# A change to a kernel

A Trainium2 kernel in Tile. Each change is traced through the code before it is run; then its result is given, and at the end why.

## The inputs

From the reference program:

~~~python
D_MODEL = 1024
BATCH = 1
SEQ = 512
DEPTH = 1
SB_HEADS = 8
SB_HEAD_DIM = 64
SB_WIDTH = SB_HEADS * SB_HEAD_DIM
SB_BLOCK = 128
POOL_WINDOWS = (2, 4, 8, 16)
POOL_GROUPS = 4
POOL_GROUP_DIM = 64
POOL_WIDTH = POOL_GROUPS * POOL_GROUP_DIM
GM_GROUPS = 4
GM_GROUP_DIM = 64
GM_WIDTH = GM_GROUPS * GM_GROUP_DIM
GM_CHUNK = 128
N_BRANCH = 3
D_FF = 4 * D_MODEL
RMS_EPS = 1e-6
IN_SIZES = (SB_WIDTH, SB_WIDTH, SB_WIDTH, POOL_WIDTH, GM_WIDTH, GM_WIDTH, N_BRANCH * D_MODEL)
D_IN = sum(IN_SIZES)
IN_SPLITS = tuple(int(s) for s in np.cumsum(IN_SIZES)[:-1])
kernel_name = "hybrid_stickbreak_pool_gmlp_block"
_drawn_inputs = setup_inputs
def setup_inputs(seed: int = 0) -> dict:
    key = jax.random.key(seed)
    ks = jax.random.split(key, 18)
    def nrm(k, shape, scale):
        return jax.random.normal(k, shape, jnp.float32) * scale
    def gain(k, shape):
        return 1.0 + 0.05 * jax.random.normal(k, shape, jnp.float32)
    return {
        "x": nrm(ks[0], (BATCH, SEQ, D_MODEL), 1.0),
        "w_in": nrm(ks[1], (DEPTH, D_MODEL, D_IN), D_MODEL ** -0.5),
        "w_pool": nrm(ks[2], (DEPTH, POOL_GROUPS, POOL_GROUP_DIM, POOL_GROUP_DIM), POOL_GROUP_DIM ** -0.5),
        "pool_scale": gain(ks[3], (DEPTH, POOL_WIDTH)),
        "gm_gain": gain(ks[4], (DEPTH, GM_WIDTH)),
        "w_spatial": nrm(ks[5], (DEPTH, GM_GROUPS, GM_CHUNK, GM_CHUNK), GM_CHUNK ** -0.5),
        "b_spatial": gain(ks[6], (DEPTH, GM_GROUPS, GM_CHUNK)),
        "w_br_sb": nrm(ks[7], (DEPTH, SB_WIDTH, D_MODEL), SB_WIDTH ** -0.5),
        "w_br_pool": nrm(ks[8], (DEPTH, POOL_WIDTH, D_MODEL), POOL_WIDTH ** -0.5),
        "w_br_gm": nrm(ks[9], (DEPTH, GM_WIDTH, D_MODEL), GM_WIDTH ** -0.5),
        "w_out": nrm(ks[10], (DEPTH, D_MODEL, D_MODEL), D_MODEL ** -0.5),
        "g_mix_pre": gain(ks[11], (DEPTH, D_MODEL)),
        "g_mix_post": gain(ks[12], (DEPTH, D_MODEL)),
        "g_ff_pre": gain(ks[13], (DEPTH, D_MODEL)),
        "g_ff_post": gain(ks[14], (DEPTH, D_MODEL)),
        "w_ff_in": nrm(ks[15], (DEPTH, D_MODEL, D_FF), D_MODEL ** -0.5),
        "w_ff_out": nrm(ks[16], (DEPTH, D_FF, D_MODEL), D_FF ** -0.5),
    }
def setup_inputs(seed=0):
    import zlib
    import numpy as np
    out = dict(_drawn_inputs(seed))
    spreads = {}
    factors = {'gm_gain': 4.758, 'b_spatial': 3.078}
    for name, (base, spread) in spreads.items():
        noise = np.random.default_rng([zlib.crc32(name.encode()), seed]).standard_normal(out[name].shape)
        drawn = base * np.exp(spread * noise) if base else spread * noise
        out[name] = __import__('jax').numpy.asarray(drawn.astype(out[name].dtype))
    for name, factor in factors.items():
        out[name] = (out[name] * factor).astype(out[name].dtype)
    return out
~~~

## The kernel

This version passes the check below.

~~~python
from contextlib import ExitStack
from itertools import chain
import concourse.bass as bass
import concourse.tile as tile
from concourse import mybir
from concourse._compat import with_exitstack
from concourse.masks import make_identity
F32 = mybir.dt.float32
F32R = mybir.dt.float32r
BF16 = mybir.dt.bfloat16
I32 = mybir.dt.int32
AF = mybir.ActivationFunctionType
ALU = mybir.AluOpType
PSUM = bass.MemoryType.PSUM
P = 128
T = 512
D = 1024
NT = T // P
KD = D // P
HEADS = 8
DH = 64
FF = 4096
EPS = 1e-6
GELU_C = 0.044715
GELU_S = 1.5957691216057308
C_Q, C_K, C_V, C_P, C_U, C_GV, C_G = 0, 512, 1024, 1536, 1792, 2048, 2304
CHUNK = 1024
AHEAD = 3
ORDERED = True
NO_SYNC = mybir.DependencyInfo(mybir.DependencyClass.NoSync, mybir.DependencyReason.DATA)
RAW, HL = 3, 6
FILLS = (2, 1, 2, 6)
WARM = 13
V_ORDER = [("x", 0), ("w",), (0, 0), ("x", 1), ("w",), (0, 1), (1, 0), (1, 1), ("w",), (0, 2), (1, 2),
           ("x", 2), (2, 0), (2, 1), (2, 2), ("w",), (0, 3), (1, 3), (2, 3), ("x", 3), (3, 0), (3, 1),
           (3, 2), (3, 3)]
@with_exitstack
def trunk_layer(ctx: ExitStack, tc: tile.TileContext, x, w_in, w_pool, pool_scale, gm_gain,
                w_spatial, b_spatial, w_br_sb, w_br_pool, w_br_gm, w_out, g_mix_pre,
                g_mix_post, g_ff_pre, g_ff_post, w_ff_in, w_ff_out, out):
    nc = tc.nc
    x2 = x[0]
    o2 = out[0]
    cst = ctx.enter_context(tc.tile_pool(name="cst", bufs=1))
    wp = ctx.enter_context(tc.tile_pool(name="wp", bufs=1))
    sb = ctx.enter_context(tc.tile_pool(name="sb", bufs=1))
    sm = ctx.enter_context(tc.tile_pool(name="sm", bufs=4))
    RINGS = {"main": 18, "out": 16, "tmp": 12, "nb": 2, "be": 2, "a": 4}
    def slot(ring, name, dt=F32):
        return sb.tile([P, T], dt, name=name, tag=ring, bufs=RINGS[ring])
    last = []
    def pe(op, *args, **kw):
        i = op(*args, **kw).ins
        if ORDERED and last:
            tc.add_manual_dep(i, last[0].name, NO_SYNC, reason="order of the program")
        last[:] = [i]
    w_in_k = w_in[0].rearrange("(k p) n -> p k n", p=P)
    w_out_k = w_out[0].rearrange("(k p) n -> p k n", p=P)
    ff_in_k = w_ff_in[0].rearrange("(k p) n -> p k n", p=P)
    ff_out_k = w_ff_out[0].rearrange("(k p) n -> p k n", p=P)
    br_sb_k = w_br_sb[0].rearrange("(k p) n -> p k n", p=P)
    br_pool_k = w_br_pool[0].rearrange("(k p) n -> p k n", p=P)
    br_gm_k = w_br_gm[0].rearrange("(k p) n -> p k n", p=P)
    plan = []
    def plan_cols(w, c0, n=256):
        first = len(plan)
        for k in range(0, w.shape[1], CHUNK // n):
            plan.append([w[:, k:k + CHUNK // n, c0:c0 + n]])
        return range(first, len(plan))
    use = {}
    use["v"] = plan_cols(w_in_k, C_V, 512)
    def plan_qk(hp):
        for n, w0 in (("q", C_Q), ("k", C_K)):
            plan.append([w_in_k[:, :, w0 + hp * P:w0 + hp * P + P]])
            use[n, hp] = range(len(plan) - 1, len(plan))
    plan_qk(0)
    plan_qk(1)
    use["u"] = plan_cols(w_in_k, C_U)
    plan_qk(2)
    use["gv"] = plan_cols(w_in_k, C_GV)
    plan_qk(3)
    use["p"] = plan_cols(w_in_k, C_P)
    PARTS = 2
    def plan_part(dd):
        for b in (1, 2):
            use["g", b, dd] = plan_cols(w_in_k, C_G + b * D + dd * 256)
        use["br", dd] = range(len(plan), len(plan) + 1)
        plan.append([br_pool_k[:, :, dd * 256:dd * 256 + 256],
                     br_gm_k[:, :, dd * 256:dd * 256 + 256]])
    for dd in range(PARTS):
        plan_part(dd)
    for dd in range(KD // 2):
        if dd >= PARTS:
            plan_part(dd)
        use["g", 0, dd] = plan_cols(w_in_k, C_G + dd * 256)
        use["sb", dd] = range(len(plan), len(plan) + 1)
        plan.append([br_sb_k[:, :, dd * 256:dd * 256 + 256]])
    for hf in range(2):
        use["wo", hf] = plan_cols(w_out_k, hf * 512, 512)
    NB = 4
    FT = FF // P // NB
    for b in range(NB):
        for f in range(0, FT, 2):
            use["f1", b, f] = plan_cols(ff_in_k, (b * FT + f) * P)
        for hf in range(2):
            use["f2", b, hf] = plan_cols(ff_out_k[:, b * FT:(b + 1) * FT, :], hf * 512, 512)
    loaded, made = [], []
    def load_chunk():
        raw = wp.tile([P, CHUNK], F32, name="raw", bufs=RAW)
        at = 0
        for v in plan[len(loaded)]:
            _, a, b = v.shape
            nc.sync.dma_start(raw[:, at:at + a * b].rearrange("p (a b) -> p a b", a=a), v)
            at += a * b
        loaded.append(raw)
    def split_chunk():
        raw = loaded[len(made)]
        hi = wp.tile([P, CHUNK], F32R, name="whi", bufs=HL)
        lo = wp.tile([P, CHUNK], F32R, name="wlo", bufs=HL)
        nc.scalar.copy(hi, raw)
        nc.vector.tensor_sub(lo, raw, hi.bitcast(F32))
        at = 0
        outs = []
        for v in plan[len(made)]:
            _, a, b = v.shape
            outs.append(tuple(t[:, at:at + a * b].rearrange("p (a b) -> p a b", a=a)
                              for t in (hi, lo)))
            at += a * b
        made.append(outs)
        if len(loaded) < len(plan):
            load_chunk()
    class Weights:
        def __init__(self, key, part=0, keep=True):
            self.chunks, self.part, self.keep = use[key], part, keep
            self.tiles = [(i, k) for i in self.chunks
                          for k in range(plan[i][part].shape[1])]
        def __len__(self):
            return len(self.tiles)
        def __getitem__(self, k):
            i, j = self.tiles[k]
            live = self.chunks.start if self.keep else i
            while len(made) < min(len(plan), i + 1 + AHEAD, live + HL):
                split_chunk()
            h, l = made[i][self.part]
            return h[:, j, :], l[:, j, :]
    def split(src, hi, lo, scale=None):
        if scale is None:
            nc.scalar.copy(hi, src)
            nc.vector.tensor_sub(lo, src, hi.bitcast(F32))
        else:
            nc.scalar.activation(hi, src, AF.Copy, scale=scale)
            nc.vector.scalar_tensor_tensor(lo, src, scale, hi.bitcast(F32), ALU.mult,
                                           ALU.subtract)
    def mm3(ps, left, right, first, last):
        (lh, ll), (rh, rl) = left, right
        pe(nc.tensor.matmul, ps, lhsT=lh, rhs=rh, start=first, stop=False)
        pe(nc.tensor.matmul, ps, lhsT=lh, rhs=rl, start=False, stop=False)
        pe(nc.tensor.matmul, ps, lhsT=ll, rhs=rh, start=False, stop=last)
    def cut(pair, s):
        return pair[0][:, s], pair[1][:, s]
    def rstd(ssq, n, name):
        v = sm.tile([P, 1], F32, name=name + "v")
        nc.vector.tensor_scalar(v, ssq, 1.0 / n, EPS, ALU.mult, ALU.add)
        r = sm.tile([P, 1], F32, name=name + "r")
        nc.gpsimd.tensor_tensor(r, v, mhalf, ALU.pow)
        return r
    def rstd2(two, name):
        s = sm.tile([P, 1], F32, name=name + "s")
        nc.vector.tensor_add(s, two[:, 0:1], two[:, 1:2])
        return rstd(s, D, name)
    def square_sum(src, acc):
        nc.scalar.activation(slot("tmp", "junk"), src, AF.Square, accum_out=acc)
    def norm(xt, gain):
        two = sm.tile([P, 2], F32, name="n2")
        for g in range(2):
            square_sum(xt[g], two[:, g:g + 1])
        r = rstd2(two, "n")
        hn = []
        for g in range(2):
            hn.append(slot("tmp", "hn"))
            nc.vector.scalar_tensor_tensor(hn[g], xt[g], r, gain[g], ALU.mult, ALU.mult)
        return hn
    def transpose_to(hn, hT, t, banks):
        for g in range(2):
            pt = banks(g).rearrange("p (j t) -> p j t", j=4)
            for j in range(4):
                pe(nc.tensor.transpose, pt[:, j, :], hn[g][:, j * P:(j + 1) * P], ident)
            ks, ts_ = slice(4 * g, 4 * g + 4), slice(t * P, (t + 1) * P)
            split(pt, hT[0][:, ks, ts_], hT[1][:, ks, ts_])
    def load_x(t, ring):
        xt = [slot(ring, "xt") for _ in range(2)]
        for g in range(2):
            nc.sync.dma_start(xt[g], x2[t * P:(t + 1) * P, g * T:(g + 1) * T])
        return xt
    def bcast_row(src, tiles):
        for g, t in enumerate(tiles):
            n = t.shape[1]
            nc.sync.dma_start(
                t, src[g * n:(g + 1) * n].rearrange("(o n) -> o n", o=1).broadcast_to([P, n]))
        return tiles
    psum = ctx.enter_context(tc.tile_pool(name="psum", bufs=1, space=PSUM))
    def bank(tag, name, dt=F32):
        return psum.tile([P, T], dt, name=name, tag=tag,
                         bufs={"mm": 3, "z": 2, "tr": 2, "av": 1}[tag])
    xts = [load_x(0, "out")]
    grow = [slot("nb", "grow") for _ in range(2)]
    for g in range(2):
        nc.vector.memset(grow[g], 0.0)
        nc.sync.dma_start(grow[g][:1, :], g_mix_pre[:, g * T:(g + 1) * T])
    load_chunk()
    load_chunk()
    xts.append(load_x(1, "out"))
    load_chunk()
    xts.append(load_x(2, "out"))
    xts.append(load_x(3, "out"))
    warm = slot("a", "warm").bitcast(BF16)[:, :T]
    nc.vector.memset(warm, 0.0)
    wps = bank("av", "warm")
    for _ in range(WARM):
        pe(nc.tensor.matmul, wps, lhsT=warm[:, :P], rhs=warm, start=True, stop=True)
    ident = cst.tile([P, P], F32, name="ident")
    make_identity(nc, ident)
    mhalf = cst.tile([P, 1], F32, name="mhalf")
    nc.gpsimd.memset(mhalf, -0.5)
    ones = slot("be", "ones")[:, :P]
    nc.vector.memset(ones, 1.0)
    zeros = cst.tile([P, 1], F32, name="zeros")
    nc.gpsimd.memset(zeros, 0.0)
    def act_pair():
        return tuple(sb.tile([P, KD, T], F32R, name=f"hT{n}", tag=f"hT{n}", bufs=1)
                     for n in range(2))
    if True:
        gpre = [bank("tr", "gpre") for _ in range(2)]
        for g in range(2):
            pe(nc.tensor.matmul, gpre[g], lhsT=ones, rhs=grow[g], start=True, stop=True)
        hT = act_pair()
        def h_at(k, ts_=slice(0, T)):
            return hT[0][:, k, ts_], hT[1][:, k, ts_]
        wv = Weights("v")
        vT = [None] * NT
        psv = [None] * NT
        def v_part(t, c):
            if c == 0:
                psv[t] = bank("mm", "psv")
            for k in range(2 * c, 2 * c + 2):
                mm3(psv[t], h_at(k, slice(t * P, (t + 1) * P)), wv[k], k == 0, k == KD - 1)
            if c == len(use["v"]) - 1:
                vT[t] = [slot("main", "v", F32R).rearrange("p (h a d) -> p h a d", h=4, a=2)
                         for _ in range(2)]
                for g in range(2):
                    split(psv[t][:, g * 256:(g + 1) * 256].rearrange("p (h d) -> p h d", h=4),
                          vT[t][g][:, :, 0, :], vT[t][g][:, :, 1, :])
        def norm_tile(t):
            transpose_to(norm(xts[t], gpre), hT, t, lambda g: bank("z", "trx"))
        for step in V_ORDER:
            if step[0] == "x":
                norm_tile(step[1])
            elif step[0] == "w":
                split_chunk()
            else:
                v_part(*step)
        def proj(wk, c):
            ps = bank("mm", "psc")
            for k in range(KD):
                mm3(ps, cut(wk[k], slice(c, c + P)), h_at(k), k == 0, k == KD - 1)
                yield
            return ps
        oT = [None] * 4
        qk = [None] * 4
        HALF = (slice(0, DH), slice(DH, P))
        def qk_pair(hp):
            up, dn = HALF
            ps = yield from proj(Weights(("q", hp)), 0)
            xq = [slot("main", "xq", F32R) for _ in range(2)]
            ql = slot("tmp", "ql", F32R)
            nc.scalar.copy(xq[0], ps)
            nc.vector.tensor_sub(ql, ps, xq[0].bitcast(F32))
            nc.scalar.copy(xq[1][dn, :], ps[dn, :])
            nc.scalar.copy(xq[0][dn, :], ql[up, :])
            nc.scalar.copy(xq[1][up, :], ql[dn, :])
            ps = yield from proj(Weights(("k", hp)), 0)
            kh = [slot("main", "kh", F32R) for _ in range(2)]
            kl = slot("main", "kl", F32R)
            nc.scalar.copy(kh[0], ps)
            nc.vector.tensor_sub(kl, ps, kh[0].bitcast(F32))
            nc.scalar.copy(kh[1][up, :], ps[dn, :])
            nc.scalar.copy(kh[1][dn, :], ps[dn, :])
            nc.scalar.copy(kh[0][dn, :], ps[up, :])
            qk[hp] = xq, kh, kl
        def stick_scores(hp, i):
            xq, kh, kl = qk[hp]
            n = (i + 1) * P
            tsl = slice(i * P, n)
            zs = [bank("z", "z") for _ in range(2)]
            for j in range(2):
                pe(nc.tensor.matmul, zs[j][:, :n], lhsT=xq[j][:, tsl], rhs=kh[j][:, :n], start=True,
                                 stop=False)
            for j in range(2):
                pe(nc.tensor.matmul, zs[j][:, :n], lhsT=xq[j][HALF[j], tsl], rhs=kl[HALF[j], :n],
                                 start=False, stop=True)
            res = []
            for j in range(2):
                nb, be = slot("nb", "nb"), slot("be", "be")
                nc.scalar.activation(nb[:, :n], zs[j][:, :n], AF.Sigmoid, scale=-0.125)
                nc.scalar.activation(be[:, :n], zs[j][:, :n], AF.Sigmoid, scale=0.125)
                for tile_, fill in ((nb, 1.0), (be, 0.0)):
                    nc.gpsimd.affine_select(tile_[:, n - P:n], tile_[:, n - P:n], [[-1, P]],
                                            ALU.is_ge, fill, base=-1, channel_multiplier=1)
                nc.vector.tensor_tensor_scan(nb[:, :n][:, ::-1], nb[:, :n][:, ::-1],
                                             zeros.broadcast_to([P, n]), 1.0, ALU.mult, ALU.add)
                nc.vector.tensor_mul(be[:, :n - 1], be[:, :n - 1], nb[:, 1:n])
                res.append(be)
            return res
        def stick_transpose(i, be):
            pt = bank("tr", "pt").rearrange("p (s t) -> p s t", s=NT)
            for s in range(i + 1):
                pe(nc.tensor.transpose, pt[:, s, :], be[:, s * P:(s + 1) * P], ident)
            parts = []
            for s0 in range(0, i + 1, 2):
                s1 = min(s0 + 2, i + 1)
                a = slot("a", "a", F32R).rearrange("p (s a t) -> p s a t", s=2, a=2)
                split(pt[:, s0:s1, :], a[:, :s1 - s0, 0, :], a[:, :s1 - s0, 1, :])
                parts.append(a)
            return parts
        def stick_values(hp, i, parts, of):
            av = bank("av", "av").rearrange("p (j a t) -> p j a t", j=2, a=2)
            for j in range(2):
                hd = 2 * hp + j
                for s in range(i + 1):
                    vv = vT[s][hd // 4][:, hd % 4, :, :].rearrange("p a d -> p (a d)")
                    pe(nc.tensor.matmul, av[:, j, :, :], lhsT=vv, rhs=parts[j][s // 2][:, s % 2, :, :],
                                     start=s == 0, stop=s == i)
            low = slot("tmp", "low")[:DH, :2 * P].rearrange("p (j t) -> p j t", j=2)
            nc.scalar.copy(low, av[DH:P, :, 0, :])
            nc.vector.tensor_add(low, av[0:DH, :, 0, :], low)
            for j in range(2):
                nc.vector.tensor_add(of[HALF[j], i * P:(i + 1) * P], av[0:DH, j, 1, :],
                                     low[:, j, :])
        def attention(fill):
            units = [(hp, i) for hp in range(4) for i in range(NT)]
            be = parts = of = None
            for u in range(len(units) + 1):
                if u:
                    hp0, i0 = units[u - 1]
                    parts = []
                    for j in range(2):
                        parts.append(stick_transpose(i0, be[j]))
                        fill(FILLS[j])
                if u < len(units):
                    hp, i = units[u]
                    while qk[hp] is None:
                        fill(1)
                    be = stick_scores(hp, i)
                fill(FILLS[2])
                if u:
                    if i0 == 0:
                        of = slot("tmp", "of")
                    stick_values(hp0, i0, parts, of)
                    if i0 == NT - 1:
                        oT[hp0] = slot("out", "oh", F32R), slot("out", "ol", F32R)
                        split(of, *oT[hp0])
                fill(FILLS[3])
        wsr = slot("tmp", "wsr").rearrange("p (g t) -> p g t", g=4)
        nc.sync.dma_start(wsr, w_spatial[0].rearrange("g t p -> t g p"))
        bsp = cst.tile([P, 2, P], F32, name="bsp")
        for g in range(4):
            nc.sync.dma_start(bsp[(g % 2) * DH:(g % 2) * DH + DH, g // 2, :],
                              b_spatial[0, g:g + 1, :].broadcast_to([DH, P]))
        gmg, = bcast_row(gm_gain[0], [cst.tile([P, 256], F32, name="gmg")])
        wsp = slot("out", "wsh", F32R), slot("out", "wsl", F32R)
        def spatial_weights():
            pw = bank("tr", "pw").rearrange("p (g t) -> p g t", g=4)
            for g in range(4):
                pe(nc.tensor.transpose, pw[:, g, :], wsr[:, g, :], ident)
            wsf = slot("tmp", "wsf")
            nc.scalar.copy(wsf, pw.rearrange("p g t -> p (g t)"))
            nc.gpsimd.affine_select(wsf.rearrange("p (g t) -> p g t", g=4),
                                    wsf.rearrange("p (g t) -> p g t", g=4), [[0, 4], [1, P]],
                                    ALU.is_ge, 0.0, base=0, channel_multiplier=-1)
            split(wsf, *wsp)
        def gelu(dst, ps):
            raw, q = slot("tmp", "ge0"), slot("tmp", "ge1")
            nc.scalar.copy(raw, ps)
            nc.scalar.activation(q, raw, AF.Square, scale=GELU_C ** 0.5)
            nc.vector.scalar_tensor_tensor(q, q, 1.0, raw, ALU.add, ALU.mult)
            nc.scalar.activation(q, q, AF.Sigmoid, scale=GELU_S)
            nc.vector.tensor_mul(dst, q, raw)
        gu = [None] * 2
        gm = [None] * 2
        vn = [None] * 2
        def gating_u():
            wk = Weights("u")
            for a in range(2):
                ps = yield from proj(wk, a * P)
                gu[a] = slot("tmp", "gu")
                gelu(gu[a], ps)
        def gating_v():
            wk = Weights("gv")
            for b in range(2):
                ps = bank("mm", "psgv")
                for c in range(2):
                    t = 2 * b + c
                    for k in range(KD):
                        mm3(ps[:, c * 256:(c + 1) * 256], h_at(k, slice(t * P, (t + 1) * P)),
                            wk[k], k == 0, k == KD - 1)
                        if k % 2:
                            yield
                gv = slot("tmp", "gv")
                gelu(gv, ps)
                for c in range(2):
                    cs = slice(c * 256, (c + 1) * 256)
                    ssq = sm.tile([P, 1], F32, name="gssq")
                    nc.scalar.activation(slot("tmp", "junk")[:, :256], gv[:, cs], AF.Square,
                                         accum_out=ssq)
                    r = rstd(ssq, 256, "g")
                    nc.vector.scalar_tensor_tensor(gv[:, cs], gv[:, cs], r, gmg, ALU.mult,
                                                   ALU.mult)
                vn[b] = slot("out", "vnh", F32R), slot("out", "vnl", F32R)
                split(gv, *vn[b])
        def gating_mix():
            for a in range(2):
                og = slot("tmp", "og")
                for b in range(2):
                    ps = bank("mm", "pmix")
                    for c in range(2):
                        cs = slice(c * 256 + a * P, c * 256 + a * P + P)
                        mm3(ps[:, c * 256:(c + 1) * 256], cut(vn[b], cs),
                            cut(wsp, slice(a * 256, (a + 1) * 256)), True, True)
                    yield
                    pv = ps.rearrange("p (c g t) -> p c g t", c=2, g=2)
                    for j in range(2):
                        rs = slice(j * DH, (j + 1) * DH)
                        nc.vector.tensor_add(
                            og[rs, b * 256:(b + 1) * 256].rearrange("p (c t) -> p c t", c=2),
                            pv[rs, :, j, :], bsp[rs, a:a + 1, :].broadcast_to([DH, 2, P]))
                nc.vector.tensor_mul(og, og, gu[a])
                gm[a] = slot("out", "gmh", F32R), slot("out", "gml", F32R)
                split(og, *gm[a])
        pool = [None] * 2
        wpb = slot("a", "wpb")[:, :2 * P].rearrange("p (a d) -> p a d", a=2)
        wph = cst.tile([P, 2, P], F32R, name="wph")
        wpl = cst.tile([P, 2, P], F32R, name="wpl")
        psc = cst.tile([P, 2], F32, name="psc")
        inv = cst.tile([P, 2, 16], F32, name="inv")
        nc.gpsimd.memset(wpb, 0.0)
        for g in range(4):
            rs = slice((g % 2) * DH, (g % 2) * DH + DH)
            nc.sync.dma_start(wpb[rs, g // 2, rs], w_pool[0, g])
        nc.sync.dma_start(psc, pool_scale[0].rearrange("(a p o) -> p a o", p=P, o=1))
        def pool_constants():
            cnt_i = cst.tile([P, 16], I32, name="cnt_i")
            nc.gpsimd.iota(cnt_i, [[1, 16]], base=1, channel_multiplier=0)
            for g in range(4):
                rs = slice((g % 2) * DH, (g % 2) * DH + DH)
                nc.vector.tensor_scalar(inv[rs, g // 2, :], cnt_i[rs, :], float(2 << g), None,
                                        ALU.min)
            nc.vector.reciprocal(inv, inv)
            split(wpb, wph, wpl)
        pooled_p = [None] * 2
        def pooling():
            wk = Weights("p")
            for a in range(2):
                tok = slot("tmp", "tok")
                ps = yield from proj(wk, a * P)
                nc.scalar.copy(tok, ps)
                def shifted_add(src, step, rows):
                    dst = slot("tmp", "win")
                    nc.vector.tensor_add(dst[rows, step:], src[rows, step:], src[rows, :-step])
                    nc.vector.tensor_copy(dst[rows, :step], src[rows, :step])
                    if rows.start:
                        nc.vector.tensor_copy(dst[:rows.start, :], src[:rows.start, :])
                    return dst
                every, upper = slice(0, P), slice(DH, P)
                cur = tok
                for step, rows in (((1, every), (2, every), (4, every), (8, upper)) if a else
                                   ((1, every), (2, upper))):
                    cur = shifted_add(cur, step, rows)
                pooled = slot("tmp", "pooled")
                for j in range(2):
                    rs = slice(j * DH, (j + 1) * DH)
                    nc.vector.scalar_tensor_tensor(pooled[rs, :], cur[rs, :],
                                                   1.0 / float(2 << (2 * a + j)), tok[rs, :],
                                                   ALU.mult, ALU.subtract)
                first = sm.tile([P, 16], F32, name="first")
                nc.vector.tensor_mul(first, cur[:, :16], inv[:, a, :])
                nc.vector.tensor_sub(pooled[:, :16], first, tok[:, :16])
                pooled_p[a] = slot("tmp", "ph", F32R), slot("tmp", "pl", F32R)
                split(pooled, *pooled_p[a])
        def pool_mix():
            for a in range(2):
                mx = bank("mm", "psm")
                mm3(mx, (wph[:, a, :], wpl[:, a, :]), pooled_p[a], True, True)
                yield
                pool[a] = slot("out", "plh", F32R), slot("out", "pll", F32R)
                split(mx, *pool[a], scale=psc[:, a:a + 1])
        accs = [None] * KD
        mT = [None] * KD
        def gate(b, dd):
            wk = Weights(("g", b, dd))
            res = []
            for e in range(2):
                ps = yield from proj(wk, e * P)
                sg = slot("tmp", "sg")
                nc.scalar.activation(sg, ps, AF.Sigmoid)
                res.append(sg)
            return res
        def branch(w, e, rhs, sg):
            ps = bank("mm", "psb")
            for k in range(len(rhs)):
                mm3(ps, cut(w[k], slice(e * P, (e + 1) * P)), rhs[k], k == 0, k == len(rhs) - 1)
                yield
            nc.vector.tensor_mul(sg, ps, sg)
        def merge_two(dd):
            s1 = yield from gate(1, dd)
            if dd == 0:
                yield from pool_mix()
            s2 = yield from gate(2, dd)
            bp, bg = (Weights(("br", dd), n) for n in range(2))
            for e in range(2):
                yield from branch(bp, e, pool, s1[e])
                yield from branch(bg, e, gm, s2[e])
                nc.vector.tensor_add(s1[e], s1[e], s2[e])
                accs[2 * dd + e] = s1[e]
        def merge_attention(dd):
            s0 = yield from gate(0, dd)
            bs = Weights(("sb", dd))
            for e in range(2):
                d = 2 * dd + e
                yield from branch(bs, e, oT, s0[e])
                nc.vector.tensor_add(s0[e], accs[d], s0[e])
                mT[d] = slot("main", "mh", F32R), slot("main", "ml", F32R)
                split(s0[e], *mT[d])
        def run(work):
            for _ in work:
                pass
        work = chain(qk_pair(1), gating_u(), qk_pair(2), gating_v(), qk_pair(3), gating_mix(), pooling(),
                     *[merge_two(dd) for dd in range(PARTS)])
        def fill(n):
            for _ in range(n):
                next(work, None)
        run(qk_pair(0))
        spatial_weights()
        pool_constants()
        attention(fill)
        run(work)
        for dd in range(KD // 2):
            if dd >= PARTS:
                run(merge_two(dd))
            run(merge_attention(dd))
    x1 = [load_x(t, "out") for t in range(NT)]
    gpost = bcast_row(g_mix_post[0], [slot("nb", "gpost") for _ in range(2)])
    gfpre = bcast_row(g_ff_pre[0], [slot("be", "gfpre") for _ in range(2)])
    gfpost = bcast_row(g_ff_post[0], [slot("a", "gfpost") for _ in range(2)])
    SETS = {"mm": ("mm", "mm", "mm", "av"), "acc": ("z", "z", "tr", "tr")}
    def bank4(which, i, name):
        return bank(SETS[which][i % 4], name)
    def token_gemm(lhs, key, which, done, by_token, between=None):
        wk = Weights(key, keep=by_token)
        n = len(wk)
        ps = [None] * NT
        step = n if by_token else CHUNK // 512
        for k0 in range(0, n, step):
            for t in range(NT):
                if k0 == 0:
                    ps[t] = bank4(which, t, "acc")
                ts_ = slice(t * P, (t + 1) * P)
                for k in range(k0, k0 + step):
                    mm3(ps[t], cut(lhs[k], ts_), wk[k], k == 0, k == n - 1)
                    if between and k == n // 2 - 1:
                        between(t)
                if k0 + step == n:
                    done(t, ps[t])
    h2 = act_pair()
    def finish_token(t, two, yg):
        r = rstd2(two, "p")
        for g in range(2):
            nc.vector.scalar_tensor_tensor(x1[t][g], yg[g], r, x1[t][g], ALU.mult, ALU.add)
    ygs = [[None, None] for _ in range(NT)]
    hns = [None] * NT
    twos = [cst.tile([P, 2], F32, name=f"two{t}") for t in range(NT)]
    def out_done(hf):
        def done(t, ps):
            square_sum(ps, twos[t][:, hf:hf + 1])
            ygs[t][hf] = slot("out", "yg")
            nc.vector.tensor_mul(ygs[t][hf], ps, gpost[hf])
            if hf and t != 2:
                settle(t)
        return done
    def settle(t):
        finish_token(t, twos[t], ygs[t])
        hns[t] = norm(x1[t], gfpre)
    def turn(t):
        transpose_to(hns[t], h2, t, lambda g: bank4("acc", 2 * t + g, "trx"))
    def turn_before(t):
        if t >= 2:
            turn(t - 2)
        if t == 3:
            settle(2)
    token_gemm(mT, ("wo", 0), "acc", out_done(0), False)
    token_gemm(mT, ("wo", 1), "mm", out_done(1), True, turn_before)
    def ff_in(ps, wk, e, ts_):
        for k in range(KD):
            mm3(ps[:, ts_], cut(wk[k], slice(e * P, (e + 1) * P)),
                (h2[0][:, k, ts_], h2[1][:, k, ts_]), k == 0, k == KD - 1)
    def ff_act(ps):
        rl = slot("tmp", "rl")
        nc.scalar.activation(rl, ps, AF.Relu)
        nc.vector.tensor_mul(rl, rl, rl)
        a = slot("main", "ah", F32R), slot("main", "al", F32R)
        split(rl, *a)
        return a
    ys = [[None, None] for _ in range(NT)]
    for b in range(NB):
        aT = []
        first = 0
        if b == 0:
            first = 4
            halves = slice(0, T // 2), slice(T // 2, T)
            wks = [Weights(("f1", b, f)) for f in (0, 2)]
            pss = [bank4("mm", f, "psf") for f in range(first)]
            for f in range(first):
                ff_in(pss[f], wks[f // 2], f % 2, halves[0])
                if f % 2:
                    turn(2 + f // 2)
            for f in range(first):
                ff_in(pss[f], wks[f // 2], f % 2, halves[1])
                aT.append(ff_act(pss[f]))
        for f in range(first, FT):
            if f % 2 == 0:
                wk = Weights(("f1", b, f))
            ps = bank4("mm", f, "psf")
            ff_in(ps, wk, f % 2, slice(0, T))
            aT.append(ff_act(ps))
        def ff_done(hf, b=b):
            def done(t, ps):
                if b == 0:
                    ys[t][hf] = slot("out", "ys")
                    nc.scalar.copy(ys[t][hf], ps)
                else:
                    nc.vector.tensor_add(ys[t][hf], ps, ys[t][hf])
                if b == NB - 1:
                    square_sum(ys[t][hf], twos[t][:, hf:hf + 1])
                    nc.vector.tensor_mul(ys[t][hf], ys[t][hf], gfpost[hf])
                    if hf:
                        finish_token(t, twos[t], ys[t])
                        for g in range(2):
                            nc.sync.dma_start(o2[t * P:(t + 1) * P, g * T:(g + 1) * T], x1[t][g])
            return done
        for hf in range(2):
            token_gemm(aT, ("f2", b, hf), ("acc", "mm")[hf], ff_done(hf), b == NB - 1 and hf == 1)
_INS = ["x", "w_in", "w_pool", "pool_scale", "gm_gain", "w_spatial", "b_spatial", "w_br_sb",
        "w_br_pool", "w_br_gm", "w_out", "g_mix_pre", "g_mix_post", "g_ff_pre", "g_ff_post",
        "w_ff_in", "w_ff_out"]
_OUTS = [((1, 512, 1024), "float32")]
def kernel(**inputs):
    import numpy as _np
    import concourse.bacc as _bacc
    import concourse.tile as _tile
    from concourse import mybir as _mybir
    from concourse.bass_utils import run_bass_kernel_spmd as _run
    nc = _bacc.Bacc("TRN2", target_bir_lowering=False, num_devices=1)
    arrays, args = {}, []
    for name in _INS:
        a = _np.ascontiguousarray(inputs[name])
        arrays[f"in_{name}_dram"] = a
        args.append(nc.dram_tensor(f"in_{name}_dram", a.shape, _mybir.dt.from_np(a.dtype),
                                   kind="ExternalInput").ap())
    for i, (shape, dtype) in enumerate(_OUTS):
        dt = _mybir.dt.from_np(_np.dtype(dtype))
        args.append(nc.dram_tensor(f"out_{i}_dram", shape, dt, kind="ExternalOutput").ap())
    with _tile.TileContext(nc) as tc:
        trunk_layer(tc, *args)
    r = _run(nc, [arrays], core_ids=[0])
    return r.results[0]["out_0_dram"]
~~~

## The check

Each version is built for the chip and then run in the instruction-level simulator with its race detector on. The run must end, and the outputs must be finite and agree with the reference within bounds. A version can fail by a data race, a semaphore race, a deadlock, NaN or inf, wrong values, a read of memory that it has not written, or a refusal by the build. The simulator fills memory that was never written with NaN and refuses most reads of bytes that still belong to an earlier tile. Tile gives a tile its slot at its first write; tiles of one tag take their slots in the order in which the code first writes them, while other ready work may be reordered; a deadlock over slots is found when the kernel is built.

## Change 1, to the kernel above

~~~diff
--- before.py
+++ after.py
@@ -30,10 +30,13 @@
 NO_SYNC = mybir.DependencyInfo(mybir.DependencyClass.NoSync, mybir.DependencyReason.DATA)
 RAW, HL = 3, 6
 FILLS = (2, 1, 2, 6)
+LEAD = 8
 WARM = 13
-V_ORDER = [("x", 0), ("w",), (0, 0), ("x", 1), ("w",), (0, 1), (1, 0), (1, 1), ("w",), (0, 2), (1, 2),
-           ("x", 2), (2, 0), (2, 1), (2, 2), ("w",), (0, 3), (1, 3), (2, 3), ("x", 3), (3, 0), (3, 1),
-           (3, 2), (3, 3)]
+V_ORDER = [("norm", 0), ("split", 1), ("turn", 0), ("split", 0), ("mm", 0, 0), ("norm", 1),
+           ("split", 1), ("mm", 0, 1), ("turn", 1), ("mm", 0, 2), ("norm", 2), ("mm", 1, 0),
+           ("mm", 1, 1), ("split", 0), ("mm", 1, 2), ("turn", 2), ("mm", 0, 3), ("mm", 1, 3),
+           ("norm", 3), ("mm", 2, 0), ("mm", 2, 1), ("turn", 3), ("mm", 2, 2), ("mm", 2, 3),
+           ("mm", 3, 0), ("mm", 3, 1), ("mm", 3, 2), ("mm", 3, 3)]
 @with_exitstack
 def trunk_layer(ctx: ExitStack, tc: tile.TileContext, x, w_in, w_pool, pool_scale, gm_gain,
                 w_spatial, b_spatial, w_br_sb, w_br_pool, w_br_gm, w_out, g_mix_pre,
@@ -113,12 +116,12 @@
             nc.sync.dma_start(raw[:, at:at + a * b].rearrange("p (a b) -> p a b", a=a), v)
             at += a * b
         loaded.append(raw)
-    def split_chunk():
+    def split_chunk(engine=nc.vector):
         raw = loaded[len(made)]
         hi = wp.tile([P, CHUNK], F32R, name="whi", bufs=HL)
         lo = wp.tile([P, CHUNK], F32R, name="wlo", bufs=HL)
         nc.scalar.copy(hi, raw)
-        nc.vector.tensor_sub(lo, raw, hi.bitcast(F32))
+        engine.tensor_sub(lo, raw, hi.bitcast(F32))
         at = 0
         outs = []
         for v in plan[len(made)]:
@@ -226,6 +229,7 @@
     nc.vector.memset(ones, 1.0)
     zeros = cst.tile([P, 1], F32, name="zeros")
     nc.gpsimd.memset(zeros, 0.0)
+    nc.scalar.activation(sm.tile([P, 1], F32, name="table"), zeros, AF.Sigmoid)
     def act_pair():
         return tuple(sb.tile([P, KD, T], F32R, name=f"hT{n}", tag=f"hT{n}", bufs=1)
                      for n in range(2))
@@ -250,15 +254,16 @@
                 for g in range(2):
                     split(psv[t][:, g * 256:(g + 1) * 256].rearrange("p (h d) -> p h d", h=4),
                           vT[t][g][:, :, 0, :], vT[t][g][:, :, 1, :])
-        def norm_tile(t):
-            transpose_to(norm(xts[t], gpre), hT, t, lambda g: bank("z", "trx"))
-        for step in V_ORDER:
-            if step[0] == "x":
-                norm_tile(step[1])
-            elif step[0] == "w":
-                split_chunk()
+        hns = {}
+        for what, *of in V_ORDER:
+            if what == "norm":
+                hns[of[0]] = norm(xts[of[0]], gpre)
+            elif what == "turn":
+                transpose_to(hns[of[0]], hT, of[0], lambda g: bank("z", "trx"))
+            elif what == "split":
+                split_chunk(nc.gpsimd if of[0] else nc.vector)
             else:
-                v_part(*step)
+                v_part(*of)
         def proj(wk, c):
             ps = bank("mm", "psc")
             for k in range(KD):
@@ -368,6 +373,10 @@
                               b_spatial[0, g:g + 1, :].broadcast_to([DH, P]))
         gmg, = bcast_row(gm_gain[0], [cst.tile([P, 256], F32, name="gmg")])
         wsp = slot("out", "wsh", F32R), slot("out", "wsl", F32R)
+        def gating_consts():
+            spatial_weights()
+            pool_constants()
+            yield
         def spatial_weights():
             pw = bank("tr", "pw").rearrange("p (g t) -> p g t", g=4)
             for g in range(4):
@@ -533,14 +542,13 @@
         def run(work):
             for _ in work:
                 pass
-        work = chain(qk_pair(1), gating_u(), qk_pair(2), gating_v(), qk_pair(3), gating_mix(), pooling(),
+        work = chain(qk_pair(1), gating_u(), qk_pair(2), gating_v(), gating_consts(), qk_pair(3), gating_mix(), pooling(),
                      *[merge_two(dd) for dd in range(PARTS)])
         def fill(n):
             for _ in range(n):
                 next(work, None)
         run(qk_pair(0))
-        spatial_weights()
-        pool_constants()
+        fill(LEAD)
         attention(fill)
         run(work)
         for dd in range(KD // 2):
~~~

### Trace

1. The hunks, in order.
   - `LEAD = 8` and a new `V_ORDER` of norm, turn, split and mm steps.
   - `split_chunk(engine=...)`: the `whi`/`wlo` subtraction may run on GpSimd.
   - A `table` activation into a new `sm` tile, reading `zeros`.
   - A loop with `hns = {}` replaces `norm_tile`. It touches `xts`, `hT`, tags `tmp`, `z` and `mm`.
   - `gating_consts()` runs `spatial_weights` and `pool_constants` inside a generator with one yield.
   - `work` holds `gating_consts()` between `gating_v()` and `qk_pair(3)`. The two direct calls become `fill(LEAD)`.

2. V order: does every read have a writer? `turn 0` precedes `mm 0 0`, `turn 1` precedes `mm 1 0`, `turn 2` precedes `mm 2 0`, and `turn 3` precedes `mm 3 0`. Each norm precedes its turn. A norm takes 4 `tmp` tiles and each earlier turn frees its `hn` pair, so 12 slots suffice. `psv[3]` needs the fourth `mm` bank, but `mm 0 3` and its split come earlier. This closes.

3. Chunks: two splits give 2 made, `mm 0 0` raises it to 4 (0+1+3), the next split gives 5, and `mm 0 2` gives 6. `("split", 0)` then makes chunk 6, the seventh, with `HL = 6`, so it waits for chunk 0, last read by `mm 3 0`. Does `mm 3 0` need chunk 6? No: it needs `turn 3` and chunk 0. The `turn` copies use other tags and may overtake the waiting copy. No cycle here.

4. GpSimd `tensor_sub(lo, raw, hi.bitcast(F32))` has all operands in SBUF, so the Trainium skill's ban on GpSimd in PSUM is not met. Tile orders the ScalarE copy before the subtraction. Whether the builder accepts an F32R result from GpSimd is not shown. Same type and place as before, so no finding is drawn.

5. `table` reads `zeros` after its memset. Space, in bytes per partition with small tiles padded to 32:
   - rings: 54 × 2048 = 110592
   - `hT`: 32768
   - `raw`: 12288
   - `whi`/`wlo`: 49152
   - `cst`: 512 + 4×1024 + 128 + 64 + 7×32 = 5024
   - `sm`: 10 tags × 4 × 32 + 4 × 64 = 1536, plus 128 new

   The sum is 211488, against about 208 KiB. It fits. `hns` is rebound to a list before the later closures run, so that name closes too.

6. `wpb` sits in tag `a` (4 slots) and is now read later. Unit (0,2) needs 4 `a` tiles. Does `wpb` block the fourth? Its readers in `split(wpb, wph, wpl)` are ScalarE and VectorE work depending only on the DMAs and the memset, outside the PE chain, so they can be scheduled early. This does not prove a cycle. `wsr` keeps one `tmp` slot longer. Beside `gu` ×2, `of`, `low`, `ge0`, `ge1`, `gv` and `junk` that makes 9 of 12.

7. The generator's position must be counted, because `pe` chains every TensorE instruction in program order. Yields:
   - `qk_pair(1)`: 1-16
   - `gating_u`: 17-32
   - `qk_pair(2)`: 33-48
   - `gating_v`: 49-64 (4 per `c`, four times)
   - `gating_consts`: 65
   - `qk_pair(3)`: 66-81
   - `gating_mix`: 82-85

   `fill(LEAD)` gives 8, unit 0 adds 2+6 for 16, and each later unit adds 2+1+2+6 = 11. The end of unit u is 16+11u. The `while qk[hp] is None` loop adds nothing: `qk[1]` is set at call 17, well before u=4.

8. First narrow place: `qk_pair(2)` runs its q copies at call 41. At u=3 the count is 38+3 = 41 just before `stick_scores(0, 3)`. Tag `main` has 18 slots: 8 for `vT`, 5 for `qk[0]` and 5 for `qk[1]`. `xq[0]` waits for scores (0,3). PE work in between is one k-projection step in a second `mm` bank. It runs, scores (0,3) follows, and the slots free. This closes.

9. Second narrow place: `qk_pair(3)`. `main` holds `vT` 8, `qk[1]` 5 and `qk[2]` 5 = 18. The `g=0` half of `vT` is read up to `stick_values(1, 3)` at u=8, and the other half by pairs 2 and 3. All five `qk[1]` tiles are read by `stick_scores(1, 3)`, in iteration u=7. So `xq[0]` of pair 3 cannot be written before scores (1,3).

10. Unit 5 ends at 71. In u=6 the first three fills reach 74: call 74 traces `nc.scalar.copy(xq[0], ps)`, which waits, and starts the k projection in a second bank. `ql` (tag `tmp`) is written by `tensor_sub(ql, ps, xq[0]...)`, so it waits as well. Unit 6 ends at 82. Call 82 traces the `kh`/`kl` copies (tag `main`, behind `xq`), which keeps the k bank, and then `gating_mix` fills the first `pmix`, the third `mm` bank.

11. In u=7, before `stick_scores(1, 3)`, `fill(2)` and `fill(1)` make calls 83, 84 and 85. Call 83 adds the first `pmix` into `og`. `og` is `slot("tmp", "og")`, first written in code order after `ql`, so it cannot get its slot yet and the first `pmix` is not released. Call 83 then runs `ps = bank("mm", "pmix")` for b=1 and issues `mm3` into it: a fourth `mm` tile against `"mm": 3`.

12. Does another release open a bank? The q bank needs `xq[0]`, the k bank needs `kh[0]`, and both need `main` slots. The first `pmix` needs `og`, behind `ql`, behind `xq[0]`. The `main` slots need scores (1,3). Those matmuls stand behind call 83's matmul through `add_manual_dep(i, last[0].name, ...)`. The cycle is closed: `pmix` b=1 → `mm` bank → `xq[0]` → scores (1,3) → `pmix` b=1.

13. Cross-check with the passing counts: without `LEAD` and the extra yield, unit u ends at 8+11u, so scores (1,3) comes at count 77. `gating_mix` starts at call 81. Only the q and k banks are then held, and no `tmp` tile blocks the PE. The lead of 8 carries the generator past that margin, which reconciles the constants.

14. Ranking: the slot cycle among `mm`, `main`, `tmp` and the PE chain follows from counts and the tag order, so it is certain under those rules, and it is found at build time. The F32R result on GpSimd is only an open question. The forecast is a deadlock, found when the kernel is built.

Verdict before the run: it deadlocks (chance of passing: 5 in 100).

### Result

The version deadlocked.

~~~text
DeadlockException: Deadlock detected!
Tile xq_1265 (needed by I-1268, InstTensorCopy from kernel.py::281) is waiting for a slot of tag 'main' of pool 'sb' (bufs=18); all of that tag's slots are held by kh_616, kh_617, kh_918, kh_919, kl_618, kl_920, v_306, v_307, v_318, v_319, v_378, v_379, v_409, v_410, xq_572, xq_573, xq_841, xq_842.
Tile whi_1651 (needed by I-1653, InstTensorCopy from kernel.py::123) is waiting for a slot of tag 'whi' (without tag= or offset=, a tile's tag is its name) of pool 'wp' (bufs=6); all of that tag's slots are held by whi_1223, whi_1274, whi_1444, whi_1475, whi_1628, whi_956.
Tile pmix_1368 (needed by I-1369, InstMatmult from kernel.py::56) is waiting for a slot of tag 'mm' of pool 'psum' (bufs=3); all of that tag's slots are held by pmix_1349, psc_1222, psc_1273.
Tile raw_1655 (needed by I-1656, InstDMACopy from kernel.py::116) is waiting for a slot of tag 'raw' (without tag= or offset=, a tile's tag is its name) of pool 'wp' (bufs=3); all of that tag's slots are held by raw_1448, raw_1479, raw_1632.
If the tiles on a line above must be live at the same time, raise bufs= for their tag or give some of them another tag.
  line 679, in kernel: with _tile.TileContext(nc) as tc:
~~~

## Trying a fix

Steps 10 to 12 found it: `xq_1265` waits for `main`, held by eight `v` and both pairs' ten tiles; `pmix_1368` waits for `mm`, held by `psc_1222`, `psc_1273`, `pmix_1349`. The second `pmix` must come after `stick_scores(1, 3)`; `LEAD = 8` puts it before.

~~~diff
--- before.py
+++ after.py
@@ -31,5 +31,5 @@
 RAW, HL = 3, 6
 FILLS = (2, 1, 2, 6)
-LEAD = 8
+LEAD = 4
 WARM = 13
 V_ORDER = [("norm", 0), ("split", 1), ("turn", 0), ("split", 0), ("mm", 0, 0), ("norm", 1),
~~~

Before `stick_scores(1, 3)` the count becomes 4 + 8 + 66 + 3 = 81. Call 82 issues the first `pmix` and call 83 the second, so both follow the scores that free `main`. Call 74, which traces `ql`, now also follows the values of unit (1,1). Space does not change. The remaining risk is a later slot wait in `tmp` or `out`, or a refusal or wrong result that the deadlock hid; the counts there leave room. Chance of passing: 85 in 100.

The patched version passed the check.

The run confirms that with `LEAD = 4` the second `pmix`, in call 83, may follow scores (1,3) at count 81, and that no later slot wait stops the build; the patched version was not run on a chip. The patch cures the fault for the check. It gives up four of the eight lead steps. By the count alone `LEAD = 5` would also put the scores ahead, but no run tested it.

## Why change 1 failed

Slots of a tag are handed out in the order of first writes, and `add_manual_dep(i, last[0].name, ...)` holds the TensorE instructions to program order. A TensorE write that needs a bank therefore cannot stand ahead of the scores that free that bank. Before the change no lead and no extra yield were there: scores (1,3) came after call 77, and `gating_mix` began only at call 81.

On a chip. The build stops while the instructions are being ordered, so no program exists and nothing reaches a chip.

The trace in hindsight. The forecast of a deadlock was right; steps 9 to 12 decided it. The link through `og` and `ql` in step 11 rests on the tag order, since no `tmp` line is printed. Step 6 left `wpb` in tag `a` without proof; the message shows no wait there, and the patched version passes with `wpb` unchanged. Step 4's open question on an F32R result from GpSimd is settled for the check by the patched version, which keeps that subtraction. Step 13's margin is borne out: halving the lead was enough, with the extra yield kept.

To carry over. When a change shifts how far interleaved generator work runs ahead of a consumer in one fixed PE order, recount the call at which each new tile of a full ring is first written against the call after which its old holders are last read. Include the PSUM banks that wait on that write. A first write that stands ahead of that read in the code may simply wait, as `xq[0]` of pair 3 still does at `LEAD = 4`; the cycle closes when a TensorE instruction ahead of the read cannot run until that write is done or a bank kept by it is free.
